# A change to a kernel

A Trainium2 kernel in raw Bass. Each change is traced through the code before it is run; then its result is given, and at the end why.

## The inputs

From the reference program:

~~~python
D_MODEL = 1024
BATCH = 1
SEQ = 512
DEPTH = 2
N_MIXERS = 2
MIX_WIDTH = D_MODEL
X_WIDTH = D_MODEL // 4
N_X_HEADS = 4
X_HEAD_DIM = X_WIDTH // N_X_HEADS
SEQ_MIX_WIDTH = MIX_WIDTH - X_WIDTH
LIN_HEAD_DIM = 128
N_LIN_HEADS = SEQ_MIX_WIDTH // LIN_HEAD_DIM
CONV_WIDTH = 4
CHUNK = 64
SB_HEAD_DIM = 64
N_SB_HEADS = SEQ_MIX_WIDTH // SB_HEAD_DIM
SB_BLOCK = 128
N_MEM = 256
D_FF = 4 * D_MODEL
EPS = 1e-6
N_A_LAYERS = (DEPTH + 1) // 2
N_B_LAYERS = DEPTH // 2
IN_A = 4 * SEQ_MIX_WIDTH + 2 * N_LIN_HEADS + X_WIDTH
IN_B = 3 * SEQ_MIX_WIDTH + X_WIDTH
DEPTH_2 = 1
MEM_LEN = 256
POOL_WIDTH = D_MODEL // 2
POOL_WINDOWS = (2, 4, 8, 16)
POOL_GROUPS = len(POOL_WINDOWS)
POOL_GROUP_WIDTH = POOL_WIDTH // POOL_GROUPS
DIFF_HEADS = 4
DIFF_HEAD_DIM = 64
DIFF_V_DIM = 2 * DIFF_HEAD_DIM
Q_WIDTH = DIFF_HEADS * 2 * DIFF_HEAD_DIM
ATTN_WIDTH = DIFF_HEADS * DIFF_V_DIM
MIX_WIDTH_2 = POOL_WIDTH + ATTN_WIDTH
Q_BLOCK = 128
ROPE_THETA = 10000.0
CROSS_HEADS = 4
NORM_EPS = 1e-6
def setup_inputs(seed=0):
    out = dict(first_inputs(seed))
    for name, value in second_inputs(seed + 1).items():
        if name != "x":
            out[name + "_2"] = value
    return out
def setup_inputs(seed=0):
    import zlib
    import numpy as np
    out = dict(_drawn_inputs(seed))
    spreads = {}
    factors = {'mem_norm': 3.485,
     'dt_bias_a': 8.0,
     'g_mix_2': 8.0,
     'pool_scale_2': 8.0,
     'lambda_q1_2': 8.0,
     'lambda_k1_2': 8.0,
     'lambda_q2_2': 4.113,
     'lambda_k2_2': 8.0,
     'g_subln_2': 34.511,
     'g_cross_2': 8.0,
     'g_mem_2': 8.0,
     'g_mlp_2': 16.411,
     'g_final_2': 8.03}
    for name, (base, spread) in spreads.items():
        noise = np.random.default_rng([zlib.crc32(name.encode()), seed]).standard_normal(out[name].shape)
        drawn = base * np.exp(spread * noise) if base else spread * noise
        out[name] = jnp.asarray(drawn.astype(out[name].dtype))
    for name, factor in factors.items():
        out[name] = (out[name] * factor).astype(out[name].dtype)
    return out
~~~

## The kernel

This version passes the check below. Parts that the changes do not touch are left out, as marked.

~~~python
import numpy as np
import concourse.bass as bass
from concourse import mybir
from contextlib import ExitStack
F32 = mybir.dt.float32
F32R = mybir.dt.float32r
ALU = mybir.AluOpType
ACT = mybir.ActivationFunctionType
AX = mybir.AxisListType
P = 128
S = 512
D = 1024
KD = D // P
NB = S // P
MEM = 256
MB = MEM // P
W = 768
NT = W // P
H_LIN = 6
UC = 256
EPS = 1e-6
# ... lines 22 to 76 left out
def program(nc, ws, xt_in, memt_in, memt2_in, par_in, con_in, rope_in, rcnt_in, out):
    ctx = ExitStack()
    with ctx:
        def sb(name, shape, dt=F32, scope=ctx, align=32):
            return scope.enter_context(nc.sbuf_tensor(name, shape, dt, align_bytes=align))
        sems = {}
# ... lines 83 to 86 left out
        RSC = sb("RSC", [P, NB])
# ... lines 88 to 90 left out
        MST = sb("MST", [P, 2, 4, NB])
        BG = sb("BG", [P, 12, NB])
        SC = sb("SC", [P, H_LIN, 8, NB])
# ... lines 94 to 103 left out
        XT = sb("XT", [P, KD, S])
# ... lines 105 to 107 left out
        Y = sb("Y", [P, KD, S])
# ... lines 109 to 118 left out
        PS = ctx.enter_context(nc.psum_tensor("PS", [P, 8, 512], F32))
        PSF = PS[:, :, :].rearrange("p b n -> p (b n)")
# ... lines 121 to 162 left out
        with ExitStack() as sc:
# ... lines 164 to 169 left out
            PA = sb("PA", [P, 2, 16 + S], scope=sc)
            LAM = sb("LAM", [P, 8], scope=sc)
            DST = sb("DST", [P, 5, 4 * NB], scope=sc)
            DMX = sb("DMX", [P, 2, 2, NB], scope=sc)
# ... lines 174 to 178 left out
        YF = Y[:, :, :].rearrange("p k n -> p (k n)")
        CONV_IN = [YF[:, 0:515], YF[:, 520:1035]]
        CONV_ACC = [YF[:, 1040:1552], YF[:, 1560:2072]]
        HALF = [YF[:, 2560 + 512 * e:3072 + 512 * e] for e in range(2)]
        HALFT = [YF[:, 1280 + 512 * e:1792 + 512 * e] for e in range(2)]
# ... lines 184 to 220 left out
        def blk(ap, b, n=P):
            return ap[:, b * n:(b + 1) * n]
# ... lines 223 to 265 left out
        def mlp_tiles(L):
            return (UPH, UPL, HH, HL) if L == 2 else (HH, HL, UPH, UPL)
        def head_bank(h):
            return 4 * (h % 2) + (2 if h < 2 else 0)
        POSTS = ["A.post", "A.post2", "B.post", "B.post2"]
# ... lines 271 to 277 stand in the diff
        def value_bank(p):
            return (p + 2) % 3
        SB_BLOCKS = (((3, 0), (3, 1), (3, 2), (3, 3), (0, 0)), ((2, 0), (2, 1), (1, 0), (2, 2), (1, 1)))
        SB_BASE = (2048, 0)
        SB_OUT = (7, 3)
        def diagonals(ap):
            return ap.rearrange("p (i x n) -> p x i n", i=2, x=5)[:, 3:5, :, :]
# ... lines 285 to 288 left out
        def _(sp):
            for k in range(0, KD, 2):
                sp.dma_start(STG[0][:, k:k + 2, :].rearrange("p k n -> p (k n)"),
                             ws[0, :, k * UC:(k + 2) * UC]).then_inc(sems[f"first{k // 2}"], 16)
# ... lines 293 to 311 left out
        def _(pool):
            pool.memset(EPST[:, :], EPS).then_inc(sems["eps"], 1)
# ... lines 314 to 316 left out
            def sum_squares(name, n=S):
                base = SQ_BASE[name]
                a0 = ADD_BASE[SUMS.index(name)]
                for k in range(1, ADDS[SUMS.index(name)] + 1):
                    pool.wait_ge(sems["sq"], base + k + 1)
                    if k == 1:
                        if a0:
                            pool.wait_ge(sems["ss"], SUMS.index(name))
                        pool.tensor_tensor(SQA[:, 0:n], SQ[:, base % 4, 0:n], SQ[:, (base + 1) % 4, 0:n],
                                           ALU.add).then_inc(sems["sqa"], 1)
                    else:
                        pool.wait_ge(sems["sqa"], a0 + k - 1)
                        pool.tensor_tensor(SQA[:, 0:n], SQA[:, 0:n], SQ[:, (base + k) % 4, 0:n],
                                           ALU.add).then_inc(sems["sqa"], 1)
# ... lines 331 to 381 left out
            pool.wait_ge(sems["ma_out"], 16)
# ... lines 383 to 395 left out
        def _(pe):
            I_ = con("ident")
            def mm(o, l, r, start, stop, **kw):
                return pe.matmul(o, l, r, start=start, stop=stop, **kw)
            def sum_tokens(name, nt=NB):
# ... lines 401 to 409 left out
                for b in range(nt):
                    last = mm(PS[:, 4, b:b + 1], blk(SQA[:, :], b), con("ones")[:, 0:1], b == 0, alone,
                              skip_group_check=True)
                if not alone:
                    pe.wait_ge(sems["sq"], m + 1)
                    for b in range(nt):
                        last = mm(PS[:, 4, b:b + 1], blk(SQ[:, m % 4, :], b), con("ones")[:, 0:1], False, True,
                                  skip_group_check=True)
# ... lines 418 to 462 left out
            def projection(name, split=None, norm=None, after=None, halfway=None, order=range(KD), behind=None, x=(HH, HL)):
                def fn(u, i, step):
                    r = u - U0[name]
                    first = r == 0 and i is None
# ... lines 467 to 549 left out
            def value_rows(u, beside):
                s, r = u % 2, u - U0["B.v"]
                pe.wait_ge(sems["lo"], u + 1)
                for t in range(NB):
# ... lines 554 to 556 left out
                    elif t % 2 == 0 and p < 3:
                        pe.wait_ge(sems["emptied_dve"], emptied("dve", U0["B.memq"], p - 1))
                    elif t % 2 == 0:
# ... lines 560 to 562 left out
                    for k in range(KD):
                        mm(bank, HH[:, k, xs], WH[s][:, k, :], k == 0, False)
                        mm(bank, HL[:, k, xs], WH[s][:, k, :], False, False)
                        last = mm(bank, HH[:, k, xs], WL[s][:, k, :], False, k == KD - 1)
                        if t % 2 and k == KD - 1:
# ... lines 568 to 598 stand in the diff
                        if n == places["every"] * i + places["scores"]:
                            scores(i)
                        if n == places["every"] * i + places["turn"]:
                            turn(i)
                        if n == places["every"] * i + places["weigh"]:
                            weigh(i)
                return step
            def cross_attention(q, k, v):
                chunks = 2
                def scores(h):
                    e = h % 2
                    if h != 1:
                        pe.wait_ge(sems["emptied_dve"], emptied("dve", U0["C.cq"] + (2 if h == 0 else 3), 1))
                    if h >= 2:
                        pe.wait_ge(sems["ma_exp"], 4 * (8 + h - 1))
                    for b in range(NB):
                        for c in range(chunks):
                            last = mm(PSF[:, (4 * e) * 512 + b * MEM:(4 * e) * 512 + (b + 1) * MEM], blk(q(h, c), b), k(h, c),
                                      c == 0, c == chunks - 1)
                    last.then_inc(sems["ma_s"], 1)
                def turn(h):
                    e = h % 2
                    pe.wait_ge(sems["ma_p"], 16 + h + 1)
                    for b in range(NB):
                        for m in range(MB):
                            last = pe.transpose(PS[:, head_bank(h) + m, b * P:(b + 1) * P],
                                                PROB[e][:, b * MEM + m * P:b * MEM + (m + 1) * P], I_)
                    last.then_inc(sems["ma_tr"], 1)
                def weigh(h):
                    e = h % 2
                    pe.wait_ge(sems["ma_pt"], 16 + h + 1)
                    for c in range(chunks):
                        for m in range(MB):
# ... lines 632 to 754 left out
                                pe.wait_ge(sems["at"], 3 * g + e + 1)
# ... lines 756 to 858 left out
                pe.wait_ge(sems["ma_out"], 8)
# ... lines 860 to 891 left out
            def stick_scores(n):
# ... lines 893 to 897 left out
                for x, h, i in ((0, 0, 4), (1, 1, 0), (2, 0, 0), (3, 1, 1), (4, 0, 1), (5, 1, 2), (6, 0, 2), (7, 1, 3),
# ... lines 899 to 903 left out
                    last = mm(stick_block(n, h, i), KB[hs, g, j * P:(j + 1) * P], QB[hs, g, t * P:(t + 1) * P], x < 3, False,
                              skip_group_check=True)
# ... lines 906 to 908 left out
            def stick_breaking():
                def tails(n):
                    e, c = n % 2, n % 2
                    pe.wait_ge(sems["sb_t"], n + 1)
                    for h in range(2):
                        if c == 0:
                            mm(stick_block(n, h, 0, 2), con("neg_ones"), TAIL[:, e, 256 * h:256 * h + 256], False, False,
                               skip_group_check=True)
                            mm(stick_block(n, h, 2), con("neg_ones"), SP[e][:, sb_at(h, 3):sb_at(h, 3) + P], False, False, skip_group_check=True)
                        else:
                            mm(stick_block(n, h, 0), con("neg_ones"), TAIL[:, e, 256 * h:256 * h + P], False, False,
                               skip_group_check=True)
                            mm(stick_block(n, h, 1, 2), con("neg_ones"), diagonals(SP[e])[:, h, :, :], False, False,
                               skip_group_check=True)
                    for o, w in ((0, 512), (512, 512), (1024, 256)):
                        last = mm(PSF[:, SB_BASE[e] + o:SB_BASE[e] + o + w], con("neg_tri"), SP[e][:, o:o + w], False, True,
                                  skip_group_check=True)
# ... lines 926 to 944 left out
            def layer_c_mixer():
                def scores(h):
                    if h:
                        pe.wait_ge(sems["df_exp"], 8 * h)
                    for c, b in ((0, 1), (1, 3), (0, 3), (1, 2), (0, 2), (1, 0), (0, 0), (1, 1)):
                        if b == 1 and c:
                            pe.wait_ge(sems["df_b"], h + 1)
                        last = mm(PSF[:, score_at(c, b):score_at(c, b) + DF_WID[b]], QC[64 * c:64 * c + 64, h, b * P:(b + 1) * P],
                                  KC[64 * c:64 * c + 64, h, 0:DF_WID[b]], True, True)
                        if b == 1:
                            last.then_inc(sems["df_s" if c else "df_b"], 1)
# ... lines 956 to 980 left out
                def turn(h, r):
# ... lines 982 to 989 left out
                def apply(h, r):
# ... lines 991 to 993 left out
                    for j in ((0,), (1, 3), (2,))[r]:
                        last = mm(PS[:, 6, j * P:S], VC[:, h, j, :], DAT[:, SB_OFF[j]:SB_OFF[j] + SB_WID[j]], r == 0, r == 2,
                                  skip_group_check=True)
# ... lines 997 to 1071 left out
            def turn_keys(L):
                pe.wait_ge(sems["emptied_act"], emptied("act", U0["AB"[L] + ".mem"], 1))
                for f in range(2):
                    for t in range(MB):
                        last = pe.transpose(PS[:, 5 + L, f * MEM + t * P:f * MEM + (t + 1) * P], KR[L][:, t, f * P:(f + 1) * P], I_)
# ... lines 1077 to 1082 left out
            sum_tokens("mem", MB)
# ... lines 1084 to 1088 left out
            pe.wait_ge(sems["kv_t"], 2)
            def beside_gate(n):
                for t in (2 * n, 2 * n + 1):
                    pe.wait_ge(sems["l2sq"], t + 1)
# ... lines 1093 to 1099 stand in the diff
                    pe.wait_ge(sems["emptied_dve"], emptied("dve", U0["A.bg"], 1))
                    for b in range(NB):
                        last = pe.transpose(PS[:, 5, b * 12:(b + 1) * 12], blk(BGT[0:12, :], b), I_[0:12, 0:12])
                    last.then_inc(sems["bg_tr"], 1)
                if n == 3:
                    mm(PS[:, 5, 64:88], con("tri_le"), SC[:, :, 0, :], True, True)
                    mm(PS[:, 5, 96:120], con("ones"), SC[:, :, 0, :], True, True).then_inc(sems["gc_mm"], 1)
                if n == 4:
# ... lines 1108 to 1110 left out
                    for ty in range(3):
                        last = pe.transpose(PS[0:64, 5, P + ty * P:2 * P + ty * P], ROWS_IN[:, ty, :], I_)
                    last.then_inc(sems["rows_tr"], 1)
            memory_a = memory_beside(0, lambda h: MQ[(h % 2) * 64:(h % 2) * 64 + 64, h // 2, :],
                                     lambda h: KT_MEM[0][(h % 2) * 64:(h % 2) * 64 + 64, h // 2, :],
                                     lambda h, m: V_MEM[0][:, m, h * 64:h * 64 + 64], GATE_PLACES,
# ... lines 1117 to 1128 left out
            memory_b = memory_beside(1, lambda h: MQB[(h % 2) * 64:(h % 2) * 64 + 64, h // 2, :],
                                     lambda h: KT_MEM[1][(h % 2) * 64:(h % 2) * 64 + 64, h // 2, :],
                                     lambda h, m: V_MEM[1][:, m, h * 64:h * 64 + 64], VALUE_PLACES,
                                     lambda: pe.wait_ge(sems["emptied_dve"], emptied("dve", U0["B.memq"], 1)))
            def beside_values(n):
                memory_b(n)
                if n == STICK_PLACE:
                    stick_scores(0)
            for r in range(NU["B.v"]):
                value_rows(U0["B.v"] + r, beside_values)
            stick_breaking()
            projection("B.out", split="B.mix", order=(6, 7, 0, 1, 2, 3, 4, 5))
            finish_post("B.post", "B.mlp")
            mlp(1)
# ... lines 1143 to 1146 left out
            projection("C.gate", after=lambda r: (sum_tokens if r == 0 else spread_tokens)("mem2", MB) if r < 2 else None)
# ... lines 1148 to 1158 left out
        def _(act):
            def A(o, i, f, **kw):
                return act.activation(o, i, f, **kw)
            def split_hi(u, i=None, step=0):
# ... lines 1163 to 1166 left out
                A(WH[s][:, :, :], STG[s][:, :, :], ACT.Copy).then_inc(sems["hi"], 1)
            def split_hi_half(u, half):
# ... lines 1169 to 1173 left out
                A(WH[s][:, ks, :], STG[s][:, ks, :], ACT.Copy).then_inc(sems["hi" if half else "hi0"], 1)
# ... lines 1175 to 1181 left out
            def operand(q, sums, src, gain, ready, used=None, hh=HH, n=S, k0=0, k1=KD):
                if used is not None:
                    act.wait_ge(sems["tile"], 2 * used)
                for k in range(k0, k1):
                    ready(k)
                    A(hh[:, k, 0:n], src[:, k, 0:n], ACT.Copy, scale=par(gain, k)).then_inc(sems["hh"], 1)
                    square(sums, k, src[:, k, 0:n], n)
            def root(name, nt=NB):
                act.wait_ge(sems["ss"], sums_done(name))
                A(RT[:, 0:nt], PS[:, 4, 0:nt], ACT.Sqrt, scale=1.0 / D, bias=EPST[:, 0:1]).then_inc(sems["sqrt"], 1)
            def factor(name):
                act.wait_ge(sems["bc"], bcast_done(name))
                A(RS[:, :], PS[:, 4, :], ACT.Copy).then_inc(sems["rs"], 1)
            def units(name, norm=None, evac=None, behind=None, post=None):
                def fn(u, i, step):
                    first = u == U0[name] and i is None
                    if post and u == U0[name] + NU[name] - 1:
# ... lines 1199 to 1205 left out
                        A(Y[:, KD - 1, :], bank, ACT.Copy).then_inc(sems["emptied_act"], 1)
# ... lines 1207 to 1222 left out
            def memory_unit(u, dst, norm=None):
# ... lines 1224 to 1227 left out
                for t in range(MB):
                    act.wait_ge(sems["tile"], 2 * u + t + 1)
                    A(dst(t), PS[:, 2 * (u % 2) + t, 0:UC], ACT.Copy, scale=RSC[:, t:t + 1]).then_inc(sems["emptied_act"], 1)
# ... lines 1231 to 1272 left out
            def out_tile(name, sums):
                def evac(u, i, step, j):
                    k = 2 * (u - U0[name]) + j
                    act.wait_ge(sems["tile"], 2 * u + j + 1)
                    bank = PS[:, 2 * (u % 2) + j, :]
                    square(sums, k, bank)
                    A(Y[:, k, :], bank, ACT.Copy).then_inc(sems["emptied_act"], 1)
                return evac
# ... lines 1281 to 1303 stand in the diff
                    if i < 7:
                        half_soft(a, i + 1)
                    half_turned(a, i)
                    beside(i)
                    half_result(a, i, dst)
            def cross_attention(scale):
                def soft(h):
# ... lines 1311 to 1314 left out
                    for b in range(NB):
                        A(PROB[e][:, b * MEM:(b + 1) * MEM], PSF[:, 2048 * e + b * MEM:2048 * e + (b + 1) * MEM], ACT.Exp,
                          scale=scale, bias=MST[:, e, 1, b:b + 1], accum_out=MST[:, e, 2, b:b + 1]).then_inc(sems["ma_exp"], 1)
                def turned(h):
# ... lines 1319 to 1322 left out
                    A(PROBT[e], PSF[:, head_bank(h) * 512:head_bank(h) * 512 + 1024], ACT.Copy).then_inc(sems["ma_pt"], 1)
# ... lines 1324 to 1339 left out
            def mix_hi(q, k, src):
                A(HH[:, k, :], src, ACT.Copy).then_inc(sems["hh"], 1)
            def delta_net():
                def decay(g):
                    for e in range(3):
                        n = 3 * g + e
                        act.wait_ge(sems["spread"], 9 * g + 3 + e + 1)
                        if g:
                            act.wait_ge(sems["at"], n - 2)
# ... lines 1349 to 1351 left out
                def copies(g, lv, e):
                    act.wait_ge(sems["lv_y"], 21 * g + 3 * lv + e + 1)
                    A(YT[e], PS[:, 3 + e, 0:256], ACT.Copy).then_inc(sems["lv_yc"], 1)
                def values(n):
                    act.wait_ge(sems["vr_mm"], n + 1)
                    act.wait_ge(sems["sc_dve"], 23)
                    for b in range(NB):
                        last = A(blk(QKV[:, 12 + n, :], b), PS[:, value_place(n), b * P:(b + 1) * P], ACT.Copy,
                                 scale=SC[:, n, 2, b:b + 1])
# ... lines 1361 to 1365 left out
                def last_level(g):
                    for e in range(3):
                        act.wait_ge(sems["lv_y"], 21 * g + 18 + e + 1)
                        A(YT[e][64:P], PS[64:P, 3 + e, 0:256], ACT.Copy).then_inc(sems["lv_yc"], 1)
                    for e in range(3):
                        n = 3 * g + e
                        act.wait_ge(sems["lv_p"], 18 * g + 15 + e + 1)
                        A(off_corner(QKV[:, 6 + n, :]), chunks(PS[0:64, e, 0:256]), ACT.Copy, scale=-1.0).then_inc(sems["xf"], 1)
                def solved(g):
                    for e in range(3):
                        n = 3 * g + e
                        act.wait_ge(sems["u_mm"], 2 * n + 1)
                        A(QKV[:, 12 + n, :], PS[:, e, :], ACT.Copy).then_inc(sems["u_sb"], 1)
                def outputs():
                    for e in range(3):
                        act.wait_ge(sems["o_mm"], e + 1)
                        A(QKV[:, e, :], PS[:, 5 + e, :], ACT.Copy).then_inc(sems["osq"], 1)
# ... lines 1383 to 1386 left out
                def roots(g):
                    act.wait_ge(sems["ow"], g + 1)
                    A(NRM[:, 0, :], NRM[:, 0, :], ACT.Sqrt, scale=1.0 / P).then_inc(sems["ort"], 1)
# ... lines 1390 to 1418 left out
                act.wait_ge(sems["ma_out"], 8)
# ... lines 1420 to 1428 left out
            def stick_size(n):
                e = n % 2
                act.wait_ge(sems["sb_z"], n + 1)
                if n >= 2:
                    act.wait_ge(sems["sb_rc"], n - 1)
                A(SP[e], PSF[:, SB_BASE[e]:SB_BASE[e] + SB_ALL], ACT.Abs).then_inc(sems["sb_az"], 1)
            def stick_exp(n):
                act.wait_ge(sems["sb_az"], n + 1)
                A(SP[n % 2], SP[n % 2], ACT.Exp, scale=-1.0).then_inc(sems["sb_e"], 1)
            def stick_log(n):
                act.wait_ge(sems["sb_e"], n + 1)
                A(SP[n % 2], SP[n % 2], ACT.Ln, bias=ONE1[:, 0:1]).then_inc(sems["sb_l"], 1)
# ... lines 1441 to 1499 left out
            def memory_tiles(u, dst):
                for t in range(MB):
                    act.wait_ge(sems["tile"], 2 * u + 2)
                    A(dst[:, t, :], early_bank(u, t), ACT.Copy,
                      scale=RSC[:, t:t + 1]).then_inc(sems["emptied_act"], 1)
# ... lines 1505 to 1517 left out
            A(KT_MEM[0][:, :, :].rearrange("p f n -> p (f n)"), PS[:, 5, :], ACT.Copy).then_inc(sems["kv_t"], 1)
# ... lines 1519 to 1523 left out
            A(KT_MEM[1][:, :, :].rearrange("p f n -> p (f n)"), PS[:, 6, :], ACT.Copy).then_inc(sems["kv_t"], 1)
            act.wait_ge(sems["par_in"], 16)
            def conv_tile(u, i, step, j):
# ... lines 1527 to 1531 left out
                A(CONV_ACC[j], CONV_IN[j][:, 0:S], ACT.Copy, scale=w).then_inc(sems["conv0"], 1)
# ... lines 1533 to 1548 left out
            def decays_1():
                act.wait_ge(sems["bg"], 1)
                A(sm[1], par("a_log", 0, 24), ACT.Exp).then_inc(sems["sc_act"], 1)
                A(sm[5], BG[:, 0:6, :].rearrange("p h b -> p (h b)"), ACT.Exp, scale=-1.0).then_inc(sems["sc_act"], 1)
                act.wait_ge(sems["sc_dve"], 2)
                A(sm[2], sm[2], ACT.Exp, scale=-1.0).then_inc(sems["sc_act"], 1)
                act.wait_ge(sems["sc_act"], 3)
                A(sm[2], sm[2], ACT.Ln, bias=ONE1[:, 0:1]).then_inc(sems["sc_act"], 1)
            def decays_2():
# ... lines 1558 to 1561 left out
                A(SC[:, :, 4, :], gc.rearrange("p (h b) -> p h b", b=NB), ACT.Copy, scale=-1.0).then_inc(sems["sc_act"], 1)
                A(row_in(0), twice, ACT.Copy).then_inc(sems["rows_in"], 1)
                A(row_in(1), twice, ACT.Exp).then_inc(sems["rows_in"], 1)
                A(sm[7], gc, ACT.Exp).then_inc(sems["sc_act"], 1)
                A(SC[:, :, 7, :], PS[:, 5, 96:120].rearrange("p (h b) -> p h b", b=NB), ACT.Exp).then_inc(sems["sc_act"], 1)
            def row_in(ty):
                return ROWS_IN[:, ty, :].rearrange("p (a n) -> p a n", a=2)[:, :, 0:24]
            def decays_3():
                act.wait_ge(sems["sc_dve"], 10)
                A(SC[:, :, 6, :], SMALL[:, 0, :].rearrange("p (h b) -> p h b", b=NB), ACT.Exp).then_inc(sems["sc_act"], 1)
            def beside_memory(i):
# ... lines 1573 to 1588 left out
                elif i == 6:
                    act.wait_ge(sems["rows_tr"], 1)
                    A(ROWS_HI.bitcast(F32R), PS[0:64, 5, P:4 * P], ACT.Copy).then_inc(sems["sc_act"], 1)
# ... lines 1592 to 1601 left out
            A(LATE[:, :], con("causal_add"), ACT.Copy).then_inc(sems["late_in"], 1)
            A(IDENT4[:, :].rearrange("p (b n) -> p b n", b=NB), bc_blocks(con("ident")), ACT.Copy).then_inc(sems["late_in"], 1)
# ... lines 1604 to 1611 left out
            def value_tiles(r, j):
                u = U0["B.v"] + r
                act.wait_ge(sems["tile"], 2 * u + j + 1)
                for t in (2 * j, 2 * j + 1):
                    last = A(VB[:, 2 * r:2 * r + 2, t, :],
                             PS[:, value_bank(2 * r + j), (t % 2) * UC:(t % 2 + 1) * UC].rearrange("p (a n) -> p a n", a=2),
                             ACT.Copy, scale=RSC[:, t:t + 1])
                last.then_inc(sems["emptied_act"], 1)
            def beside_memory(i):
                if i == 1:
                    value_tiles(0, 0)
                elif i == 2:
                    value_tiles(0, 1)
                elif i == 3:
                    split_hi(U0["B.v"] + 2)
                elif i == 4:
                    value_tiles(1, 0)
                elif i == 5:
                    value_tiles(1, 1)
                    stick_size(0)
                elif i == 6:
                    stick_exp(0)
                elif i == 7:
                    stick_log(0)
            act.preload_act_table_set("natural_log_exp_and_others")
            act.wait_ge(sems["rsc"], sums_done("B.in"))
            memory_halves(1, MO, beside_memory)
            value_tiles(2, 0)
            value_tiles(2, 1)
            split_hi(U0["B.out"])
            stick_breaking()
            A(WARM[:, :], EPST[:, :], ACT.Sqrt)
            units("B.out", evac=out_tile("B.out", "B.post"), post="B.post")
            operand("B.mlp", "B.mlp", XT, "pre_mlp1", lambda k: x_new("B.post", k), used=U0["B.mlp"])
            mlp(1)
# ... lines 1647 to 1654 left out
            def memory_norm(r):
                if r == 0:
                    act.wait_ge(sems["mem2_in"], 16)
                    for k in range(KD):
                        square("mem2", k, MX2[:, k, :], MEM)
                elif r == 1:
                    root("mem2", MB)
                elif r == 2:
                    act.wait_ge(sems["bc"], bcast_done("mem2"))
                    A(RS2[:, :], PS[:, 4, 0:MEM], ACT.Copy).then_inc(sems["rs"], 1)
            units("C.gate", evac=gate_sig, behind=memory_norm)
            act.wait_ge(sems["lam"], 2)
            A(LAM[:, 2:4], LAM[:, 0:2], ACT.Exp).then_inc(sems["lam_act"], 1)
            act.wait_ge(sems["tile"], 2 * U0["C.mem"])
            for k in range(KD):
                A(MH2[:, k, :], MX2[:, k, :], ACT.Copy, scale=par("g_mem", k)).then_inc(sems["hh"], 1)
            def exponentials(h, c):
# ... lines 1672 to 1677 left out
                for b in range(NB):
                    o, n = DF_OFF[b], DF_WID[b]
                    A((DP1 if c else DP0[h % 2])[:, o:o + n], PSF[:, score_at(c, b):score_at(c, b) + n], ACT.Exp, scale=64 ** -0.5,
                      bias=DMX[:, c, 1, b:b + 1], accum_out=DST[:, c, NB * h + b:NB * h + b + 1]).then_inc(sems["df_exp"], 1)
            def turned_weights(h, r):
# ... lines 1683 to 1686 left out
                A(DAT[:, 512 * r:512 * r + n], PS[:, 7, 0:n], ACT.Copy).then_inc(sems["df_at"], 1)
# ... lines 1688 to 1718 left out
            A(RMSD, RMSD, ACT.Sqrt, scale=1.0 / P, bias=EPST[:, 0:1]).then_inc(sems["df_rt"], 1)
# ... lines 1720 to 1739 left out
        def _(dve):
# ... lines 1741 to 1756 left out
            def units(name, norm=None, evac=None, behind=None, post=False):
                def fn(u, i, step):
                    first = u == U0[name] and i is None
# ... lines 1760 to 1782 left out
            def add_to(dst, name):
                def evac(u, i, step, j):
                    k = 2 * (u - U0[name]) + j
                    tt(dst[:, k, :], dst[:, k, :], PS[:, 2 * (u % 2) + j, :], ALU.add).then_inc(sems["emptied_dve"], 1)
                return evac
            def mlp(L):
                name = "ABC"[L] + ".mlp"
                ub = U0[name]
                dst = XT if L == 2 else Y
# ... lines 1792 to 1802 left out
                def down(u, i, step, t, j):
                    dve.wait_ge(sems["tile"], lin(2 * u + j + 1, 2 * step, i))
                    tt(dst[:, t, :], dst[:, t, :], PS[:, 2 * (u % 2) + j, :], ALU.add).then_inc(sems["emptied_dve"], 1)
# ... lines 1806 to 1834 left out
            def post_and_operand(post, gain, q, gain_in):
# ... lines 1836 to 1846 left out
                for k in range(KD):
                    dve.wait_ge(sems["y_scaled"], n + k + 1)
                    tt(XT[:, k, :], XT[:, k, :], PS[:, 5 + k % 2, :], ALU.add).then_inc(sems["x_new"], 1)
                    if k + 1 < KD:
                        scaled(k + 1)
# ... lines 1852 to 1860 stand in the diff
                e, n = i % 2, 8 * a + i
                dve.wait_ge(sems["ma_exp"], 2 * n + 2)
                dve.reciprocal(MST[:, e, 3, 0:2], MST[:, e, 2, 0:2]).then_inc(sems["ma_ri"], 1)
                dve.wait_ge(sems["ma_ri"], n + 1)
                p = HALF[e].rearrange("p (b m) -> p b m", b=2)
                tt(p, p, MST[:, e, 3, 0:2].unsqueeze(2).to_broadcast([P, 2, MEM]), ALU.mult).then_inc(sems["ma_p"], 1)
            def memory_half(a, i):
                half_normalise(a, i)
                if i + 1 < 8:
                    half_top(a, i + 1)
            def cross_attention(scale):
# ... lines 1872 to 1878 stand in the diff
                    dve.tensor_scalar(MST[:, e, 1, :], MST[:, e, 0, :], -scale, None, ALU.mult).then_inc(sems["ma_nm"], 1)
                def normalise(h):
                    e = h % 2
                    n = 16 + h
                    dve.wait_ge(sems["ma_exp"], 4 * n - 28)
                    dve.reciprocal(MST[:, e, 3, :], MST[:, e, 2, :]).then_inc(sems["ma_ri"], 1)
                    dve.wait_ge(sems["ma_ri"], n + 1)
                    p = PROB[e].rearrange("p (b m) -> p b m", b=NB)
                    tt(p, p, MST[:, e, 3, :].unsqueeze(2).to_broadcast([P, NB, MEM]), ALU.mult).then_inc(sems["ma_p"], 1)
# ... lines 1888 to 1899 left out
            def delta_net():
                def prepare(g):
# ... lines 1902 to 1913 left out
                    for e in range(3):
                        n = 3 * g + e
                        dve.wait_ge(sems["kq_mm"], 2 * n + 2)
                        tt(AT[e], PS[:, e, :], DT[e], ALU.mult).then_inc(sems["at"], 1)
# ... lines 1918 to 1937 left out
                def keys(n, bank):
# ... lines 1939 to 1942 left out
                    tt(blocks(KDC[n % 3]), blocks(PS[:, bank, :]), per_block(SC[:, n, 6, :]), ALU.mult).then_inc(sems["rk"], 1)
                    dve.memset(chunks(QKV[64:P, 6 + n, :])[:, :, 0:64], 0.0).then_inc(sems["zeroed"], 1)
                def norm_sums(g, bank):
                    dve.wait_ge(sems["oss"], g + 1)
                    tt(NRM[:, 0, :].rearrange("p (h b) -> p h b", b=NB), PS[:, bank, 0:12].rearrange("p (h b) -> p h b", b=NB),
                       SC[:, 3 * g:3 * g + 3, 3, :], ALU.add).then_inc(sems["ow"], 1)
# ... lines 1949 to 1961 left out
                def recur(g):
                    for b in range(NB):
                        i = 9 * g + 3 * (b - 1)
                        if b:
                            for e in range(3):
                                dve.wait_ge(sems["sc_ws"], i + e + 1)
                                tt(VN[e], blk(QKV[:, 12 + 3 * g + e, :], b), PS[:, e, 0:P], ALU.subtract).then_inc(sems["vn"], 1)
                        if b == NB - 1:
                            continue
                        for e in range(3):
# ... lines 1972 to 1974 left out
                            else:
                                stt(STATE[:, e, :], STATE[:, e, :], SC[:, 3 * g + e, 7, b:b + 1], PS[:, e, P:2 * P], ALU.mult,
                                    ALU.add).then_inc(sems["st"], 1)
# ... lines 1978 to 2026 left out
            def stick_breaking():
                def softplus(n):
# ... lines 2029 to 2037 left out
                    if c == 0:
                        tt(tail[:, :, 1, :], five[:, :, 2, :], d[:, :, 0, :], ALU.add).then_inc(sems["sb_u"], 1)
                        dve.wait_ge(sems["sb_u"], n // 2 + 1)
                        tt(tail[:, :, 0, :], five[:, :, 1, :], tail[:, :, 1, :], ALU.add).then_inc(sems["sb_t"], 1)
                    else:
                        tt(tail[:, :, 0, :], five[:, :, 1, :], d[:, :, 0, :], ALU.add).then_inc(sems["sb_t"], 1)
# ... lines 2044 to 2111 left out
            hb = lambda ap: ap.rearrange("p (h b) -> p h b", b=NB)
            sm = [SMALL[:, r, :] for r in range(8)]
            step_ = [0]
            def sc(ins):
                step_[0] += 1
                ins.then_inc(sems["sc_dve"], 1)
                dve.wait_ge(sems["sc_dve"], step_[0])
            def decays_1():
# ... lines 2120 to 2122 left out
                sc(tt(sm[0], BG[:, 6:12, :].rearrange("p h b -> p (h b)"), par("dt", 0, 24), ALU.add))
                sc(stt(sm[2], sm[0], -1.0, sm[0], ALU.mult, ALU.max))
                dve.wait_ge(sems["sc_act"], 4)
                sc(stt(sm[3], sm[0], 0.0, sm[2], ALU.max, ALU.add))
                sc(stt(SC[:, :, 0, :], hb(sm[3]), -1.0, hb(sm[1]), ALU.mult, ALU.mult))
                sc(dve.tensor_scalar(sm[5], sm[5], 1.0, None, ALU.add))
                sc(dve.reciprocal(SC[:, :, 1, :], hb(sm[5])))
            def marks():
                one = con("ident")
                for pattern, c in (("p (h b) -> p h b", slice(0, 6)), ("p (h b) -> p b h", slice(8, 12))):
                    sc(dve.tensor_reduce(sm[2][:, c], one[:, 0:24].rearrange(pattern, b=NB), AX.X, ALU.add))
                    sc(dve.tensor_reduce(sm[3][:, c], one[:, 32:56].rearrange(pattern, b=NB), AX.X, ALU.add))
                sc(tt(IND[:, :], sm[2][:, 0:6], sm[3][:, 0:6], ALU.add))
                sc(tt(SMALL[:, 4, 8:12], sm[2][:, 8:12], sm[3][:, 8:12], ALU.add))
            def decays_2():
                dve.wait_ge(sems["l2ss"], 6)
                sc(dve.tensor_scalar(sm[6], PS[:, 6, 0:24], EPS, None, ALU.add))
                sc(dve.reciprocal(sm[6], sm[6]))
                sc(tt(hb(sm[2]), SC[:, :, 1, :], hb(sm[6]), ALU.mult))
                row = ROWS_IN[:, 2, :].rearrange("p (a n) -> p a n", a=2)[:, :, 0:24]
                dve.tensor_copy(row, sm[2].unsqueeze(1).to_broadcast([P, 2, 24])).then_inc(sems["rows_in"], 1)
            def decays_3():
                dve.wait_ge(sems["sc_act"], 7)
                sc(tt(hb(sm[0]), hb(PS[:, 5, 96:120]), SC[:, :, 4, :], ALU.add))
                sc(tt(SC[:, :, 5, :], hb(sm[2]), hb(sm[7]), ALU.mult))
            def rows():
# ... lines 2149 to 2161 stand in the diff
                tt(TMP[t // 3][t % 3][:, :], PS[:, 2 * (u % 2) + j, :], RS[:, :], ALU.mult).then_inc(sems["emptied_dve"], 1)
            half_top(0, 0)
            for r in range(NU["A.gate"]):
                u = U0["A.gate"] + r
                for i in ((0, 1, 2, 3), (4, 5, 6), (7,))[r]:
# ... lines 2167 to 2170 left out
                    elif i == 1:
                        decays_1()
                    elif i == 3:
                        decays_2()
                    elif i == 5:
# ... lines 2176 to 2211 left out
            for n in range(2):
                dve.tensor_tensor_reduce(out=PA[:, n, 64:128], in0=par(("lq1", "lq2")[n], 0, 64), in1=par(("lk1", "lk2")[n], 0, 64),
                                         scale=1.0, scalar=0.0, op0=ALU.mult, op1=ALU.add, accum_out=LAM[:, n:n + 1])\
# ... lines 2215 to 2217 left out
            def pool_windows(g):
# ... lines 2219 to 2226 left out
                for lv in range(g + 1):
                    dve.wait_ge(sems["pool_s"], before + lv)
                    dst = PA[:, lv % 2, :]
                    sh = 2 ** lv
                    tt(dst[:, 16:16 + S], src[:, 16:16 + S], src[:, 16 - sh:16 - sh + S], ALU.add).then_inc(sems["pool_s"], 1)
# ... lines 2232 to 2237 left out
            def rope(t):
# ... lines 2239 to 2246 left out
                tt(x, x, r, ALU.add).then_inc(sems["rope_done"], 1)
# ... lines 2248 to 2261 left out
            dve.tensor_scalar(LAM[:, 5:6], LAM[:, 4:5], -LAM_INIT, None, ALU.add).then_inc(sems["lam"], 1)
            def top(h, c):
# ... lines 2264 to 2269 left out
                tt(three, three, con("causal_add").unsqueeze(1).to_broadcast([P, 3, P]), ALU.add).then_inc(sems["df_mask"], 1)
# ... lines 2271 to 2424 left out
    def const(name, v, at=0):
# ... lines 2426 to 2454 left out
~~~

## The check

Each version is built for the chip and then run in the instruction-level simulator with its race detector on. The run must end, and the outputs must be finite and agree with the reference within bounds. A version can fail by a data race, a semaphore race, a deadlock, NaN or inf, wrong values, a read of memory that it has not written, or a refusal by the build. The simulator fills memory that was never written with NaN and refuses most reads of bytes that still belong to an earlier tile.

## Change 1, to the kernel above

~~~diff
--- before.py
+++ after.py
@@ -271,7 +271,14 @@
         FILL = (2, 5)
         PAIRED = ("A.mlp", "B.qk", "B.mlp", "C.u")
         VIDX = {"C.v": 0}
-        MEM_BANKS = ((4, 7), (3, 7))
+        PAIR_SCORES = ((4, 6), (3, 6))
+        PAIR_TURNED = 7
+        def pair_scores(a):
+            first, second = PAIR_SCORES[a]
+            n = 512 * (second - first)
+            at = 512 * first + PAIR_AT - (PSF.shape[1] - 2 * n)
+            return PSF[:, PSF.shape[1] - 2 * n:].rearrange("p (x n) -> p x n", x=2)[:, :, at:at + MEM]
+        PAIR_AT = 256
         GATE_PLACES = {"scores": 0, "turn": 8, "weigh": 12, "every": 5}
         VALUE_PLACES = {"scores": 1, "turn": 16, "weigh": 24, "every": 10}
         STICK_PLACE = 62
@@ -568,31 +575,29 @@
                             last.then_inc(sems["tile"], 1)
                         beside(32 * r + 8 * t + k)
             def memory_beside(a, q, k, v, places, ready):
-                sbank, tbank = MEM_BANKS[a]
+                tbank = PAIR_TURNED
                 def scores(i):
-                    h, half = i // 2, i % 2
+                    pair, b = i // NB, i % NB
                     if i:
                         pe.wait_ge(sems["ma_exp"], 2 * (8 * a + i))
                     else:
                         ready()
-                    for b in range(2):
-                        last = mm(PS[:, sbank, b * MEM:(b + 1) * MEM], blk(q(h), 2 * half + b), k(h), True, True)
-                    last.then_inc(sems["ma_s"], 1)
+                    for x in range(2):
+                        h = 2 * pair + x
+                        mm(PS[:, PAIR_SCORES[a][x], PAIR_AT:PAIR_AT + MEM], blk(q(h), b), k(h), True, True).then_inc(sems["ma_s"], 1)
                 def turn(i):
                     pe.wait_ge(sems["ma_p"], 8 * a + i + 1)
                     if i:
                         pe.wait_ge(sems["ma_out"], 8 * a + i)
-                    for b in range(2):
-                        for m in range(MB):
-                            last = pe.transpose(PS[:, tbank, m * MEM + b * P:m * MEM + (b + 1) * P],
-                                                HALF[i % 2][:, b * MEM + m * P:b * MEM + (m + 1) * P], I_)
+                    for n in range(2 * MB):
+                        last = pe.transpose(PS[:, tbank, n * P:(n + 1) * P], blk(HALF[i % 2], n), I_)
                     last.then_inc(sems["ma_tr"], 1)
                 def weigh(i):
-                    h = i // 2
                     pe.wait_ge(sems["ma_pt"], 8 * a + i + 1)
                     for m in range(MB):
-                        last = mm(PS[64 * (h % 2):64 * (h % 2) + 64, tbank, 0:MEM], v(h, m), blk(HALFT[i % 2], m, MEM),
-                                  m == 0, m == MB - 1)
+                        for x in range(2):
+                            last = mm(PS[64 * x:64 * x + 64, tbank, 0:P], v(2 * (i // NB) + x, m), blk(HALFT[i % 2], MB * x + m),
+                                      m == 0, m == MB - 1, skip_group_check=True)
                     last.then_inc(sems["ma_o"], 1)
                 def step(n):
                     for i in range(8):
@@ -1093,7 +1098,7 @@
                     if t == 6:
                         pe.wait_ge(sems["sc_dve"], 7)
                     for b in range(NB):
-                        c = NB * t + b if t < 6 else 256 + NB * (t - 6) + b
+                        c = NB * t + b if t < 6 else 88 + NB * (t - 6) + b
                         last = mm(PS[:, 6, c:c + 64], blk(SQ[:, t % 4, :], b), con("ones")[:, 0:64], True, True)
                     last.then_inc(sems["l2ss"], 1)
                 if n == 0:
@@ -1281,23 +1286,21 @@
             def x_new(name, k):
                 act.wait_ge(sems["x_new"], 8 * POSTS.index(name) + k + 1)
             def half_soft(a, i):
-                sbank, e = MEM_BANKS[a][0], i % 2
+                e = i % 2
                 act.wait_ge(sems["ma_nm"], 8 * a + i + 1)
                 if i >= 2:
                     act.wait_ge(sems["ma_tr"], 8 * a + i - 1)
-                for b in range(2):
-                    A(HALF[e][:, b * MEM:(b + 1) * MEM], PS[:, sbank, b * MEM:(b + 1) * MEM], ACT.Exp, scale=64 ** -0.5,
-                      bias=MST[:, e, 1, b:b + 1], accum_out=MST[:, e, 2, b:b + 1]).then_inc(sems["ma_exp"], 1)
+                for x in range(2):
+                    A(HALF[e][:, x * MEM:(x + 1) * MEM], PS[:, PAIR_SCORES[a][x], PAIR_AT:PAIR_AT + MEM], ACT.Exp, scale=64 ** -0.5,
+                      bias=MST[:, e, 1, x:x + 1], accum_out=MST[:, e, 2, x:x + 1]).then_inc(sems["ma_exp"], 1)
             def half_turned(a, i):
                 act.wait_ge(sems["ma_tr"], 8 * a + i + 1)
                 if i >= 2:
                     act.wait_ge(sems["ma_o"], 8 * a + i - 1)
-                A(HALFT[i % 2], PS[:, MEM_BANKS[a][1], :], ACT.Copy).then_inc(sems["ma_pt"], 1)
+                A(HALFT[i % 2], PS[:, PAIR_TURNED, :], ACT.Copy).then_inc(sems["ma_pt"], 1)
             def half_result(a, i, dst):
-                h = i // 2
                 act.wait_ge(sems["ma_o"], 8 * a + i + 1)
-                A(dst[64 * (h % 2):64 * (h % 2) + 64, h // 2, (i % 2) * MEM:(i % 2 + 1) * MEM],
-                  PS[64 * (h % 2):64 * (h % 2) + 64, MEM_BANKS[a][1], 0:MEM], ACT.Copy).then_inc(sems["ma_out"], 1)
+                A(blk(dst[:, i // NB, :], i % NB), PS[:, PAIR_TURNED, 0:P], ACT.Copy).then_inc(sems["ma_out"], 1)
             def memory_halves(a, dst, beside):
                 half_soft(a, 0)
                 for i in range(8):
@@ -1852,9 +1855,8 @@
                     operand_lo(q, XT, gain_in, k0=k, k1=k + 1)
             def half_top(a, i):
                 e, n = i % 2, 8 * a + i
-                dve.wait_ge(sems["ma_s"], n + 1)
-                dve.tensor_reduce(MST[:, e, 0, 0:2], PS[:, MEM_BANKS[a][0], :].rearrange("p (b m) -> p b m", b=2), AX.X, ALU.max)\
-                    .then_inc(sems["ma_max"], 1)
+                dve.wait_ge(sems["ma_s"], 2 * n + 2)
+                dve.tensor_reduce(MST[:, e, 0, 0:2], pair_scores(a), AX.X, ALU.max).then_inc(sems["ma_max"], 1)
                 dve.wait_ge(sems["ma_max"], n + 1)
                 dve.tensor_scalar(MST[:, e, 1, 0:2], MST[:, e, 0, 0:2], -(64 ** -0.5), None, ALU.mult).then_inc(sems["ma_nm"], 1)
             def half_normalise(a, i):
@@ -1872,7 +1874,7 @@
                 def top(h):
                     e = h % 2
                     n = 16 + h
-                    dve.wait_ge(sems["ma_s"], n + 1)
+                    dve.wait_ge(sems["ma_s"], 32 + h + 1)
                     dve.tensor_reduce(MST[:, e, 0, :], PSF[:, 2048 * e:2048 * e + 1024].rearrange("p (b m) -> p b m", b=NB),
                                       AX.X, ALU.max).then_inc(sems["ma_max"], 1)
                     dve.wait_ge(sems["ma_max"], n + 1)
@@ -2149,13 +2151,13 @@
                 dve.wait_ge(sems["sc_act"], 8)
                 lo = ROWS_HI[32:64]
                 sc(tt(lo.bitcast(F32R), PS[32:64, 5, P:4 * P], lo, ALU.subtract))
-                dve.wait_ge(sems["ma_s"], 8)
+                dve.wait_ge(sems["ma_s"], 16)
                 for ty in range(3):
                     sc(tt(chunks(ROWS[ty]), ROWS_HI[:, ty * P:(ty + 1) * P].unsqueeze(1).to_broadcast([64, NB, P]),
                           MARK.unsqueeze(2).to_broadcast([64, NB, P]), ALU.mult))
             def decays_4():
                 dve.wait_ge(sems["l2ss"], 12)
-                sc(dve.tensor_scalar(SC[:, :, 3, :], hb(PS[:, 6, 256:280]), EPS, P * P * EPS, ALU.add, ALU.mult))
+                sc(dve.tensor_scalar(SC[:, :, 3, :], hb(PS[:, 6, 88:112]), EPS, P * P * EPS, ALU.add, ALU.mult))
             def gate_tile(u, i, step, j):
                 t = 2 * (u - U0["A.gate"]) + j
                 dve.wait_ge(sems["tile"], 2 * u + j + 1)
~~~

### Trace

1. Hunks in order.
 - Constants: `MEM_BANKS` becomes `PAIR_SCORES = ((4, 6), (3, 6))`, `PAIR_TURNED = 7`, `PAIR_AT = 256`, and the view `pair_scores`.
 - `memory_beside`: a step is now a head pair × one 128-row block. Scores go to two banks, `ma_s` rises by 2 per step, and the turn and weigh layout in bank 7 changes.
 - `beside_gate`: late sums move from column 256 to 88 of bank 6.
 - ACT: `half_soft`, `half_turned`, `half_result` follow the new banks and shape.
 - DVE: `half_top` reads `pair_scores(a)` and waits `2 * n + 2`.
 - Counts: `top` waits `32 + h + 1`; `rows` waits `ma_s` 16.
 - `decays_4` reads bank 6, columns 88:112.

2. View arithmetic, PSF width 4096.
 - a=0: n=1024, base 2048, `at` = 2048+256-2048 = 256. This gives columns 2304 (bank 4, column 256) and 3328 (bank 6, column 256).
 - a=1: n=1536, base 1024, `at` = 1536+256-1024 = 768. This gives 1792 (bank 3, column 256) and 3328 (bank 6, column 256).
 - Both views match `PS[:, PAIR_SCORES[a][x], PAIR_AT:PAIR_AT + MEM]`, and 768+256 fits within 1536.

3. Semaphore counts.
 - Each score matmul increments `ma_s`, so step n is complete at 2n+2: 2 at n=0, 16 at n=7, 32 at n=15. `top(0)` waits 33, which the first cross-attention `last.then_inc(sems["ma_s"], 1)` supplies. `rows` at 16 is all of phase A.
 - `ma_exp` still rises by 2 per step, so `2 * (8 * a + i)` holds. `ma_tr`, `ma_pt`, `ma_o`, `ma_out` keep one per step, so the cross-attention bases of 16 and the waits on 8 and 16 hold.

4. Turn and weigh.
 - HALF is x × 256 memory slots. Transposed block n = 2x+m lands at column n·128, and `weigh` reads `blk(HALFT[i % 2], MB * x + m)`, the same index.
 - Outputs sit at partitions 0:64 and 64:128, with order m0x0, m0x1, m1x0, m1x1.
 - Does x=1's start clear x=0's partial sum? PSUM clearing covers only the 32-partition quadrants written, as the Trainium skill's PSUM page states, and the two halves use different quadrants. It does not.
 - `half_result` copies all 128 partitions to `dst[:, i // NB, ...]`, block i % 4. Heads 0 and 1 form row 0, heads 2 and 3 row 1, as before. HALF and HALFT keep 512 columns.
 - The two score matmuls of one step use row halves 0 and 64 but different banks.

5. Late sums in bank 6. For t=0..5, c is at most 23 and the write ends before 87. For t=6..11, c = 88..111 and the write ends before 175. `decays_4` reads 88:112, exactly the first columns of those writes. Scores start at 256, so the bytes are disjoint. Every matmul here is a single start-and-stop group, so clearing bits in the bank costs nothing in phase A.

6. Bank sharing in phase A. Bank 6 is now also read by DVE (`half_top`) and ACT (`half_soft`), while PE writes sums and DVE reads columns 0:24 in `decays_2`. Is each pair ordered?
 - `scores(i + 1)` waits for exp of step i, so score writes are guarded against step i's reads.
 - For the sums, `pe.wait_ge(sems["l2sq"], t + 1)` may imply an order, but the lines that increment `l2sq` and place `beside_gate` are left out.
 - `decays_2` waits `l2ss` 6, and nothing printed orders its read against an ACT exp of bank 6. The PSUM page counts two engines in one bank and quadrant as a collision, reads included. This is a possible conflict, and its overlap is not settled by the printed lines.

7. Phase B: who else uses bank 6? `SB_BASE = (2048, 0)`, and the widths 512, 512, 256 in `tails` make n=0 occupy PSF 2048:3328. That is bank 4, bank 5 and bank 6 columns 0:256. The new scores use bank 6 columns 256:512, so the bytes do not overlap. Before the change, memory B used banks 3 and 7, disjoint from 4 to 6.

8. Trip order on PE. `beside(32 * r + 8 * t + k)` runs n from 0 to 95. VALUE_PLACES has scores at 10i+1: i=0 at 1, i=6 at 61, i=7 at 71. `STICK_PLACE = 62` issues `stick_scores(0)` between the last two. It writes with `x < 3` as start and stop False: start for the first three blocks, none for the rest. The group stays open until `tails(0)` in `stick_breaking()`, after all 96 places.

9. Does `scores(7)` at n=71 disturb the open group? It issues `mm(PS[:, PAIR_SCORES[a][x], PAIR_AT:PAIR_AT + MEM], ..., True, True)` with x=1 in bank 6, with 128 output partitions. The PSUM page says a start matmul clears the written bits of the whole 2 KiB bank on every quadrant it writes, whichever columns it addresses. So the bits of bank 6 columns 0:256 become clear, while the stick scores' data stays. PE runs matmuls in program order, so this happens on every schedule.

10. Consequence. `stick_size(0)` reads data only, so it still sees the right logits. Then `tails(0)` runs `mm(PSF[:, SB_BASE[e] + o:...], con("neg_tri"), SP[e][:, o:o + w], False, True, ...)` with o=1024, w=256 on bank 6. It and any earlier `neg_ones` matmul into these columns are meant to add to the logits. With the bits clear, the first of them overwrites, and the logits of two 128×128 blocks are lost. The result is finite, but the weights for those blocks lack their logits. No intervening matmul can restore both the bits and the logits: `stick_scores(0)` is issued once, at 62. The lost term is the query-key score itself, far above rounding.

11. A second matter at the same place: at n=62 PE writes bank 6 shortly after `scores(6)`, while DVE's max and ACT's exp of step 6 read that bank. The waits at lines 893 to 897 are left out. If none covers `ma_exp`, this is a bank conflict as well, on disjoint bytes.

12. Weighing. The counts, views and layouts close. The cleared bits in bank 6 follow from printed lines on every schedule and corrupt two stick-breaking blocks. The bank conflicts in steps 6 and 11 would be met earlier, but rest on left-out waits. The forecast is wrong values, with a bank conflict as the main alternative.

Verdict before the run: it gives wrong values (chance of passing: 8 in 100).

### Result

The version failed with a data race.

~~~text
PsumBankConflict: PSUM bank conflict (core 0): DVE READ(PS) and the earlier PE WRITE(PS) both use PSUM bank 6, partitions 0-31, and nothing orders them: the earlier instruction is PE instruction #748 and engine DVE is only synchronized with PE instructions through #736.
Prior Instruction I-1181 :  PE Matmult out=[dt.float32@PS_set+3077:[[4096, 128], [1, 64]]] in=[dt.float32@CON_set+768:[[2048, 128], [1, 64]], dt.float32@SQ_set+640:[[2048, 128], [1, 128]]] start_tensor_calc=True stop_tensor_calc=True tile_size=(128, 128) tile_position=(0, 0) 
Current Instruction I-11632 : DVE TensorReduce wait:S[ma_s]>=4 out=[dt.float32@MST_set+16:[[32, 128], [1, 2]]] in=[dt.float32@PS_set+2304:[[4096, 128], [1024, 2], [1, 256]]] op=AluOpType.max axis=AxisListType.X  update:S[ma_max]++1
~~~

## Trying a fix

Step 6 listed this pair without settling it: `half_top(0, 1)`, waiting `ma_s` 4, reads bank 6 through `PS_set+2304`, while PE #748 writes sum column 5 at `PS_set+3077`; DVE knows PE only through #736. Step 9's cleared bits share the bank, so both scores must leave it.

~~~diff
--- before.py
+++ after.py
@@ -272,12 +272,8 @@
         PAIRED = ("A.mlp", "B.qk", "B.mlp", "C.u")
         VIDX = {"C.v": 0}
-        PAIR_SCORES = ((4, 6), (3, 6))
+        PAIR_SCORES = (4, 3)
         PAIR_TURNED = 7
         def pair_scores(a):
-            first, second = PAIR_SCORES[a]
-            n = 512 * (second - first)
-            at = 512 * first + PAIR_AT - (PSF.shape[1] - 2 * n)
-            return PSF[:, PSF.shape[1] - 2 * n:].rearrange("p (x n) -> p x n", x=2)[:, :, at:at + MEM]
-        PAIR_AT = 256
+            return PS[:, PAIR_SCORES[a], :].rearrange("p (x m) -> p x m", x=2)
         GATE_PLACES = {"scores": 0, "turn": 8, "weigh": 12, "every": 5}
         VALUE_PLACES = {"scores": 1, "turn": 16, "weigh": 24, "every": 10}
@@ -585,5 +581,7 @@
                     for x in range(2):
                         h = 2 * pair + x
-                        mm(PS[:, PAIR_SCORES[a][x], PAIR_AT:PAIR_AT + MEM], blk(q(h), b), k(h), True, True).then_inc(sems["ma_s"], 1)
+                        if x:
+                            pe.wait_ge(sems["ma_s"], 2 * (8 * a + i) + 1)
+                        mm(PS[:, PAIR_SCORES[a], x * MEM:(x + 1) * MEM], blk(q(h), b), k(h), True, True).then_inc(sems["ma_s"], 1)
                 def turn(i):
                     pe.wait_ge(sems["ma_p"], 8 * a + i + 1)
@@ -1292,5 +1290,5 @@
                     act.wait_ge(sems["ma_tr"], 8 * a + i - 1)
                 for x in range(2):
-                    A(HALF[e][:, x * MEM:(x + 1) * MEM], PS[:, PAIR_SCORES[a][x], PAIR_AT:PAIR_AT + MEM], ACT.Exp, scale=64 ** -0.5,
+                    A(HALF[e][:, x * MEM:(x + 1) * MEM], PS[:, PAIR_SCORES[a], x * MEM:(x + 1) * MEM], ACT.Exp, scale=64 ** -0.5,
                       bias=MST[:, e, 1, x:x + 1], accum_out=MST[:, e, 2, x:x + 1]).then_inc(sems["ma_exp"], 1)
             def half_turned(a, i):
~~~

Both heads' scores fit one 512-column bank, 4 or 3, as before the change, so bank 6 again belongs to the sums and later to the stick scores. The heads use different row halves, so the second matmul waits for `ma_s` at 2n+1, which the first supplies; no deadlock and no changed count follows. The remaining risk is the new turn, weigh and result layout in bank 7, and left-out readers of the results. Chance of passing: 84 in 100.

The patched version passed the check.

The pass confirms that taking phase A's second-head scores out of bank 6 cures the reported conflict; it was not run on a chip. It gives up separate banks for a step's two heads, whose matmuls now take turns. No run tested that wait or the phase B move alone. "both scores must leave it" is too strong: in each phase only the x=1 score stood in bank 6, and waits could also have ordered the reported pair.

## Why change 1 failed

The rule is the PSUM page's: two engines in one bank × 32-partition quadrant at once collide, whatever the columns. Before the change `MEM_BANKS[0]` was `(4, 7)`, so bank 6 held no phase A scores.

The page has a second rule, for the patch: unordered TensorE writes from different row tiles of one tiling mode into one bank and quadrant also collide, so the two heads, now in one bank, need a wait, here the added one on `ma_s`, or an explicit drain. On a chip, overlapping accesses would raise `PSUM_COLLISION` and mostly corrupt the read.

The trace in hindsight. Step 6 listed DVE's `half_top` read and PE's sums in bank 6, then said that the sums' `l2sq` wait may imply an order, named only `decays_2` against an ACT exp as a possible conflict, and called its overlap not settled. Step 12 put the phase B fault first for that reason, although phase A runs earlier.

The printed code pointed to the gap: `scores(i + 1)` waits for exp of step i, but sums after `scores(i)` have only `l2sq`, whose increments are left out, and `half_top` waits only on `ma_s`; the message shows that `l2sq` does not close it. The guard `if t == 6: pe.wait_ge(sems["sc_dve"], 7)` likely holds the late sums behind the DVE read in `decays_2`, at other columns of bank 6, so the bank is the unit to order. Step 5's disjoint bytes settle no collision.

The fault of steps 9 and 10 stands by the PSUM page, but no run reached it: `scores(7)` at place 71 starts in bank 6 after `stick_scores(0)` at 62. The patched version lacks it at the same places, because both phase B scores go to bank 3 and the stick scores of n=0 lie in banks 4 to 6. Step 11's possible conflict goes with it.

To carry over. When a change moves data into a PSUM bank that another stage already uses, pair the accesses of different engines to the same 32-partition quadrants of that bank, reads included and at any column, and find what orders each pair. A read that waits for its own matmul says nothing about later matmuls into the same bank.
